# Storing the new convolution state through a TensorE transpose and two contiguous DMAs instead of four strided ones

A Trainium2 kernel in raw Bass, reviewed for correctness before it was run.

## The reference

~~~python
import jax, jax.numpy as jnp
from jax import lax
import numpy as np
D_MODEL = 1024
BATCH = 1
SEQ = 256
DEPTH = 1
DEC_BATCH = 1
DEC_SEQ = 64
PAST_LEN = 512
CHUNK = 64
HEAD_DIM = 64
MIX_DIM = D_MODEL
ATT_DIM = MIX_DIM // 2
N_HEADS = ATT_DIM // HEAD_DIM
N_KV_HEADS = max(1, N_HEADS // 4)
Q_PER_KV = N_HEADS // N_KV_HEADS
KV_DIM = N_KV_HEADS * HEAD_DIM
CONV_DIM = MIX_DIM - ATT_DIM
CONV_W = 3
WINDOW = 128
WIN_CHUNKS = WINDOW // CHUNK
IN_DIM = ATT_DIM + 2 * KV_DIM + 3 * CONV_DIM
SPLITS = (ATT_DIM, ATT_DIM + KV_DIM, ATT_DIM + 2 * KV_DIM,
          ATT_DIM + 2 * KV_DIM + CONV_DIM, ATT_DIM + 2 * KV_DIM + 2 * CONV_DIM)
N_EXPERTS = 32
TOP_K = 4
D_FF = D_MODEL
SWIGLU_LIMIT = 7.0
SWIGLU_ALPHA = 1.702
ROW_BLOCK = 128
EPS = 1e-6
NEG = -1e30
kernel_name = 'hybrid_swa_sink_shortconv_moe_stream_step'
def _rms(x, g):
    xf = x.astype(jnp.float32)
    y = xf * lax.rsqrt(jnp.mean(xf * xf, axis=-1, keepdims=True) + EPS)
    return (y * g.astype(jnp.float32)).astype(x.dtype)
def _project(xn, w_in, q_g, k_g):
    q, k, v, bg, cg, hc = jnp.split(xn @ w_in, SPLITS, axis=-1)
    lead = xn.shape[:-1]
    q = _rms(q.reshape(*lead, N_HEADS, HEAD_DIM), q_g)
    k = _rms(k.reshape(*lead, N_KV_HEADS, HEAD_DIM), k_g)
    v = v.reshape(*lead, N_KV_HEADS, HEAD_DIM)
    return q, k, v, bg, cg * hc
def _sink_attention(q, k, v, key_valid, sinks):
    s = jnp.einsum('...qhgd,...khd->...hgqk', q, k).astype(jnp.float32) * (HEAD_DIM ** -0.5)
    if key_valid is not None:
        s = jnp.where(key_valid[..., None, None, None, :], s, NEG)
    sink = jnp.broadcast_to(sinks.astype(jnp.float32).reshape(N_KV_HEADS, Q_PER_KV, 1, 1),
                            s.shape[:-1] + (1,))
    p = jax.nn.softmax(jnp.concatenate([s, sink], axis=-1), axis=-1)[..., :-1]
    return jnp.einsum('...hgqk,...khd->...qhgd', p.astype(v.dtype), v)
def _window_attention_prompt(q, k, v, sinks):
    b, s = q.shape[0], q.shape[1]
    nc = s // CHUNK
    qb = q.reshape(b, nc, CHUNK, N_KV_HEADS, Q_PER_KV, HEAD_DIM)
    def band(t):
        tc = jnp.pad(t, ((0, 0), (WINDOW, 0), (0, 0), (0, 0))).reshape(
            b, nc + WIN_CHUNKS, CHUNK, N_KV_HEADS, HEAD_DIM)
        return jnp.concatenate([tc[:, i:i + nc] for i in range(WIN_CHUNKS + 1)], axis=2)
    key_pos = (jnp.arange(nc)[:, None] * CHUNK - WINDOW
               + jnp.arange((WIN_CHUNKS + 1) * CHUNK)[None, :])
    o = _sink_attention(qb, band(k), band(v), key_pos >= 0, sinks)
    return o.reshape(b, s, ATT_DIM)
def _window_attention_sample(q, k_ctx, v_ctx, sinks):
    b, s = q.shape[0], q.shape[1]
    qb = q.reshape(b, s, N_KV_HEADS, Q_PER_KV, HEAD_DIM)
    o = _sink_attention(qb, k_ctx, v_ctx, None, sinks)
    return o.reshape(b, s, ATT_DIM)
def _causal_conv(u_ctx, w):
    n = u_ctx.shape[1] - (CONV_W - 1)
    y = u_ctx[:, 0:n] * w[0]
    for j in range(1, CONV_W):
        y = y + u_ctx[:, j:j + n] * w[j]
    return y
def _moe(x2d, w_router, b_router, w_gu, b_gu, w_down, b_down):
    t, d = x2d.shape
    logits = (x2d @ w_router).astype(jnp.float32) + b_router.astype(jnp.float32)
    top_logits, top_idx = lax.top_k(logits, TOP_K)
    gates = jax.nn.softmax(top_logits, axis=-1)
    tk = t * TOP_K
    flat_e = top_idx.reshape(tk)
    order = jnp.argsort(flat_e, stable=True)
    sorted_e = flat_e[order]
    counts = jnp.bincount(flat_e, length=N_EXPERTS)
    padded = (counts + ROW_BLOCK - 1) // ROW_BLOCK * ROW_BLOCK
    pad_ends = jnp.cumsum(padded)
    pad_starts = pad_ends - padded
    starts = jnp.cumsum(counts) - counts
    dest = pad_starts[sorted_e] + (jnp.arange(tk) - starts[sorted_e])
    n_blocks = -(-tk // ROW_BLOCK) + N_EXPERTS
    rows = n_blocks * ROW_BLOCK
    row_token = jnp.zeros((rows,), jnp.int32).at[dest].set((order // TOP_K).astype(jnp.int32))
    row_gate = jnp.zeros((rows,), jnp.float32).at[dest].set(gates.reshape(tk)[order])
    block_e = jnp.minimum(jnp.searchsorted(pad_ends, jnp.arange(n_blocks) * ROW_BLOCK, side='right'),
                          N_EXPERTS - 1)
    xb = x2d[row_token].reshape(n_blocks, ROW_BLOCK, d)
    def expert_block(args):
        xe, e = args
        gu = xe @ w_gu[e] + b_gu[e]
        g, u = gu[:, :D_FF], gu[:, D_FF:]
        g = jnp.minimum(g, SWIGLU_LIMIT)
        u = jnp.clip(u, -SWIGLU_LIMIT, SWIGLU_LIMIT)
        h = (u + 1) * (g * jax.nn.sigmoid(SWIGLU_ALPHA * g))
        return h @ w_down[e] + b_down[e]
    yb = lax.map(expert_block, (xb, block_e))
    yrows = yb.reshape(rows, d) * row_gate[:, None].astype(yb.dtype)
    return jnp.zeros_like(x2d).at[row_token].add(yrows)
def _merge_and_ffn(x, att, conv_out, w_out, norm2_g, w_router, b_router, w_gu, b_gu, w_down, b_down):
    h = x + jnp.concatenate([att, conv_out], axis=-1) @ w_out
    hn = _rms(h, norm2_g)
    ff = _moe(hn.reshape(-1, D_MODEL), w_router, b_router, w_gu, b_gu, w_down, b_down)
    return h + ff.reshape(h.shape)
def setup_inputs(seed: int = 0) -> dict:
    key = jax.random.key(seed)
    ks = jax.random.split(key, 19)
    win_cache = min(WINDOW, PAST_LEN)
    def nrm(k, shape, scale=1.0):
        return jax.random.normal(k, shape, jnp.float32) * scale
    return {
        'x_prompt': nrm(ks[0], (BATCH, SEQ, D_MODEL)),
        'x_sample': nrm(ks[1], (DEC_BATCH, DEC_SEQ, D_MODEL)),
        'cache_k': nrm(ks[2], (DEPTH, DEC_BATCH, win_cache, N_KV_HEADS, HEAD_DIM)),
        'cache_v': nrm(ks[3], (DEPTH, DEC_BATCH, win_cache, N_KV_HEADS, HEAD_DIM)),
        'state_conv': nrm(ks[4], (DEPTH, DEC_BATCH, CONV_W - 1, CONV_DIM)),
        'norm1_g': 1.0 + nrm(ks[5], (DEPTH, D_MODEL), 0.1),
        'w_in': nrm(ks[6], (DEPTH, D_MODEL, IN_DIM), D_MODEL ** -0.5),
        'q_norm_g': 1.0 + nrm(ks[7], (DEPTH, HEAD_DIM), 0.1),
        'k_norm_g': 1.0 + nrm(ks[8], (DEPTH, HEAD_DIM), 0.1),
        'sinks': nrm(ks[9], (DEPTH, N_HEADS), 1.0),
        'conv_w': nrm(ks[10], (DEPTH, CONV_W, CONV_DIM), CONV_W ** -0.5),
        'w_out': nrm(ks[11], (DEPTH, MIX_DIM, D_MODEL), MIX_DIM ** -0.5),
        'norm2_g': 1.0 + nrm(ks[12], (DEPTH, D_MODEL), 0.1),
        'w_router': nrm(ks[13], (DEPTH, D_MODEL, N_EXPERTS), D_MODEL ** -0.5),
        'b_router': nrm(ks[14], (DEPTH, N_EXPERTS), 0.01),
        'w_gu': nrm(ks[15], (DEPTH, N_EXPERTS, D_MODEL, 2 * D_FF), D_MODEL ** -0.5),
        'b_gu': nrm(ks[16], (DEPTH, N_EXPERTS, 2 * D_FF), 0.01),
        'w_down': nrm(ks[17], (DEPTH, N_EXPERTS, D_FF, D_MODEL), D_FF ** -0.5),
        'b_down': nrm(ks[18], (DEPTH, N_EXPERTS, D_MODEL), 0.01),
    }
def reference(x_prompt, x_sample, cache_k, cache_v, state_conv, norm1_g, w_in, q_norm_g, k_norm_g,
              sinks, conv_w, w_out, norm2_g, w_router, b_router, w_gu, b_gu, w_down, b_down):
    win_cache = cache_k.shape[2]
    hp, hs = x_prompt, x_sample
    kp_l, vp_l, cp_l, ks_l, vs_l, cs_l = [], [], [], [], [], []
    for l in range(DEPTH):
        moe_w = (w_router[l], b_router[l], w_gu[l], b_gu[l], w_down[l], b_down[l])
        q, k, v, bg, u = _project(_rms(hp, norm1_g[l]), w_in[l], q_norm_g[l], k_norm_g[l])
        att = _window_attention_prompt(q, k, v, sinks[l])
        cv = _causal_conv(jnp.pad(u, ((0, 0), (CONV_W - 1, 0), (0, 0))), conv_w[l])
        hp = _merge_and_ffn(hp, att, bg * cv, w_out[l], norm2_g[l], *moe_w)
        kp_l.append(k[:, -WINDOW:])
        vp_l.append(v[:, -WINDOW:])
        cp_l.append(u[:, -(CONV_W - 1):])
        q, k, v, bg, u = _project(_rms(hs, norm1_g[l]), w_in[l], q_norm_g[l], k_norm_g[l])
        k_ctx = jnp.concatenate([cache_k[l], k], axis=1)
        v_ctx = jnp.concatenate([cache_v[l], v], axis=1)
        att = _window_attention_sample(q, k_ctx, v_ctx, sinks[l])
        u_ctx = jnp.concatenate([state_conv[l], u], axis=1)
        cv = _causal_conv(u_ctx, conv_w[l])
        hs = _merge_and_ffn(hs, att, bg * cv, w_out[l], norm2_g[l], *moe_w)
        ks_l.append(k_ctx[:, -win_cache:])
        vs_l.append(v_ctx[:, -win_cache:])
        cs_l.append(u_ctx[:, -(CONV_W - 1):])
    return (hp, hs, jnp.stack(kp_l), jnp.stack(vp_l), jnp.stack(cp_l),
            jnp.stack(ks_l), jnp.stack(vs_l), jnp.stack(cs_l))
_drawn_inputs = setup_inputs
def setup_inputs(seed=0):
    import zlib
    import numpy as np
    out = dict(_drawn_inputs(seed))
    spreads = {}
    factors = {'q_norm_g': 2.719, 'sinks': 8.0, 'b_gu': 8.0, 'b_down': 8.0}
    for name, (base, spread) in spreads.items():
        noise = np.random.default_rng([zlib.crc32(name.encode()), seed]).standard_normal(out[name].shape)
        drawn = base * np.exp(spread * noise) if base else spread * noise
        out[name] = __import__('jax').numpy.asarray(drawn.astype(out[name].dtype))
    for name, factor in factors.items():
        out[name] = (out[name] * factor).astype(out[name].dtype)
    return out
~~~

## The kernel before

This version passed the check below.

Parts that the change does not touch are left out, as marked.

~~~python
import itertools
from contextlib import ExitStack
import concourse.bass as bass
from concourse import mybir
ALU = mybir.AluOpType
ACT = mybir.ActivationFunctionType
AX = mybir.AxisListType
F32 = mybir.dt.float32
F32R = mybir.dt.float32r
I32 = mybir.dt.int32
P = 128
CHUNK = 64
HEAD_DIM = 64
TOP_K = 4
EPS = 1e-6
LIMIT = 7.0
ALPHA = 1.702
CAP = 64
NO_LOGIT = 3.0e38
def hybrid_layer_kernel(nc, x_prompt, x_sample, cache_k, cache_v, state_conv, norm1_g, w_in, q_norm_g,
                        k_norm_g, sinks, conv_w, w_out, norm2_g, w_router, b_router, w_gu, b_gu,
                        w_down, b_down, y_prompt, y_sample, new_k_prompt, new_v_prompt,
                        new_conv_prompt, new_k_sample, new_v_sample, new_conv_sample):
    SEQ, D = x_prompt.shape[1:]
    DEC = x_sample.shape[1]
    IN_DIM = w_in.shape[2]
    NH = sinks.shape[1]
    NKV = cache_k.shape[3]
    KV = NKV * HEAD_DIM
    ATT = NH * HEAD_DIM
    CONV = conv_w.shape[2]
    CW = conv_w.shape[1]
    WIN = cache_k.shape[2]
    NE = w_router.shape[2]
    FF = w_down.shape[2]
    KT = D // P
    FT = FF // P
    CT = CONV // P
    TOK = SEQ + DEC
    NT = 3
    TT = [(0, P), (P, P), (2 * P, DEC)]
    HALF = D // 2
    QT = ATT // P
    NCH = TOK // CHUNK
    SAMPLE = NCH - 1
    MIX = (ATT + CONV) // P
    QKV = ATT + 2 * KV
    PAIRS = NE // 2
    ROUNDS = -(-TOK // CAP)
    FLAT = 2 * FF
    GUC, DNC = KT, FT * D // FLAT
    CH = GUC + DNC
    FPC = FLAT // D
    RING = 16
# ... lines 55 to 58 left out
    with ctx:
        def sb(name, shape, dt=F32):
            return ctx.enter_context(nc.sbuf_tensor(name, shape, dt))
        class Region:
            def __init__(self, name, size):
                sb(name, [P, size // 4])
                self.base = nc.sbuf_base - size
                self.size, self.name = size, name
                self.at = 0
            def put(self, name, *shape, dt=F32, at=None, rows=P):
                size = 4
                for d in shape:
# ... lines 71 to 73 left out
                self.at = at + -(-size // 32) * 32
                return nc.alloc_sbuf_tensor_at(name, [rows, *shape], dt, offset=self.base + at)
        def sem(name):
            return ctx.enter_context(nc.semaphore(name))
        ps = ctx.enter_context(nc.psum_tensor("ps", [P, 8, 512], F32))
        V_CONV, V_QG, V_KG = 0, CW * CT, CW * CT + 1
        V_STATE = V_KG + 1
        V_G2 = V_STATE + (CW - 1) * CT
        NV = V_G2 + KT
        UW = SEQ + DEC + 2 * (CW - 1)
        SLOT = FLAT * 4
        ring_region = Region("ring_region", (RING + 1) * SLOT)
        ring = ring_region.put("ring", RING, FLAT)
        FREE_SLOTS = 2
        w_qkv = ring_region.put("w_qkv", KT, QKV, at=FREE_SLOTS * SLOT)
        QKV_SLOTS = ring_region.at // SLOT
        w_chc = ring_region.put("w_chc", KT, 2 * CONV)
        w_b = ring_region.put("w_b", KT, CONV)
        BCH_SLOTS = ring_region.at // SLOT
        w_o = ring_region.put("w_o", MIX, D)
        mix_02 = ring_region.put("mix_02", MIX, P + DEC)
        uT = ring_region.put("uT", CT, UW)
        mix_1 = ring_region.put("mix_1", MIX, P)
        MIX_AT = [(mix_02, 0), (mix_1, 0), (mix_02, P)]
# ... lines 98 to 103 left out
        gu_sb = work_region.put("gu_sb", FLAT)
        b_dn = work_region.put("b_dn", D, rows=NE)
        b_dn_room = work_region.put("b_dn_room", D, at=work_region.at - D * 4)
        gu_chunk = work_region.put("gu_chunk", FLAT, at=2 * KT * 2 * CAP * 4)
# ... lines 108 to 116 left out
        ohT = work_region.put("ohT", NT * P, dt=F32R)
        gatesT = work_region.put("gatesT", NT * P, rows=NE)
        gatesT_room = work_region.put("gatesT_room", 512, at=work_region.at - NT * P * 4)
        ge = work_region.put("ge", FT, 2 * CAP, at=8192)
# ... lines 121 to 126 left out
        cv_nat = work_region.put("cv_nat", KV)
        vec_rows = work_region.put("vec_rows", P, rows=NV)
        xnT = work_region.put("xnT", KT, TOK, at=8192)
        w_rt = work_region.put("w_rt", KT, NE)
# ... lines 131 to 133 left out
        c_sb = work_region.put("c_sb", TOK)
        probsT = work_region.put("probsT", 2, 512, at=28672)
        qk_sq = work_region.put("qk_sq", 1 + QT, TOK, at=32768)
        junk = work_region.put("junk", D, at=28672)
        hT_short = work_region.put("hT_short", KT, DEC, at=16384)
        hT = work_region.put("hT", KT, P, at=8192)
        ident = sb("ident", [P, P])
        const_region = Region("const_region", 4 * P * 4)
        ones = const_region.put("ones", P)
        before = const_region.put("before", P)
        head_ones = const_region.put("head_ones", P)
        ckT = const_region.put("ckT", P)
        pieces_chunk = [b_dn_room[:, 0:512], b_dn_room[:, 512:D], gatesT_room[:, :],
                        const_region.put("const_room", 512, at=0)[:, :]]
        fold = sb("fold", [P, NE])
        row_ids = sb("row_ids", [P, CAP])
        eps = sb("eps", [P, 1])
        vec = sb("vec", [P, NV])
        u_last = sb("u_last", [P, 2, CT, CW - 1])
        sink_row = sb("sink_row", [P, NH])
        sink = sb("sink", [P, NH // 2])
        b_rt = sb("b_rt", [P, NE])
        g2 = sb("g2", [P, KT])
        b_guT = sb("b_guT", [P, NE, 2 * FT])
        g1 = sb("g1", [P, KT])
        x = sb("x", [P, NT, D])
        hn = sb("hn", [P, NT, D])
        qk_room = qk_sq[:, :, :].rearrange("p a t -> p (a t)")
        probs = qk_room[:, 0:4 * 256].rearrange("p (b k) -> p b k", b=4)
        cv = qk_room[:, 4 * 256:4 * 256 + UW - (CW - 1)]
        smx = sb("smx", [P, 8, 4])
        st = sb("st", [P, 4, NT])
        lg = sb("lg", [P, NT, NE])
        top8 = sb("top8", [P, NT, 8])
        left = sb("left", [P, NT, NE])
        sel = sb("sel", [P, NT, NE])
        neg_top = sb("neg_top", [P, NT])
        gates = sb("gates", [P, NT, NE])
        gsum = sb("gsum", [P, NT])
        rank = sb("rank", [P, NT, NE])
        counts = sb("counts", [P, NE], I32)
        most = sb("most", [P, 1])
        most_i = sb("most_i", [P, 1], I32)
        gate_row = sb("gate_row", [P, 1])
        x_in = [sem(f"x_in{t}") for t in range(NT)]
        wqkv_in = [sem(f"wqkv_in{k}") for k in range(KT // 2)]
        g1_in, warm, wch_in, wb_in, wo_in = sem("g1_in"), sem("warm"), sem("wch_in"), sem("wb_in"), sem("wo_in")
        first_marked = sem("first_marked")
        b_down_in, sink_in, router_in = sem("b_down_in"), sem("sink_in"), sem("router_in")
        vec_in, bias_in, ck_in, cv_in = (sem(n) for n in ("vec_in", "bias_in", "ck_in", "cv_in"))
        chunk_in = [sem(f"chunk_in{q}") for q in range(RING)]
        gu_in, halves_in = sem("gu_in"), sem("halves_in")
        early_in, late_in, pieces_in = sem("early_in"), sem("late_in"), sem("pieces_in")
        chunk_used = sem("chunk_used")
        kv_stored = sem("kv_stored")
        y_stored = sem("y_stored")
        zeroed, consts, eps_set, heads_set = sem("zeroed"), sem("consts"), sem("eps_set"), sem("heads_set")
        router_set, conv_pad = sem("router_set"), sem("conv_pad")
        x_sumsq, x_std, x_rstd, x_scaled = (sem(n) for n in ("x_sumsq", "x_std", "x_rstd", "x_scaled"))
        vec_turned, vec_ready = sem("vec_turned"), sem("vec_ready")
        x_turned, xnT_ready = sem("x_turned"), sem("xnT_ready")
        qk_done, qk_squared, head_ss, head_std, head_rstd, qk_ready = (sem(n) for n in (
            "qk_done", "qk_squared", "head_ss", "head_std", "head_rstd", "qk_ready"))
        v_done, v_ready = sem("v_done"), sem("v_ready")
        u_kept, conv_stored, wo_used = sem("u_kept"), sem("conv_stored"), sem("wo_used")
        bch_done, c_copied, u_ready, cv_step, conv_mixed = (sem(n) for n in (
            "bch_done", "c_copied", "u_ready", "cv_step", "conv_mixed"))
        sink_set, scores_done, smx_step, smx_neg, exp_done, probs_ready = (sem(n) for n in (
            "sink_set", "scores_done", "smx_step", "smx_neg", "exp_done", "probs_ready"))
        probs_turned, probsT_ready, att_done, att_mixed = (sem(n) for n in (
            "probs_turned", "probsT_ready", "att_done", "att_mixed"))
        k_turned, k_out_ready = sem("k_turned"), sem("k_out_ready")
        out_done, h_ready, h_sumsq, h_std, h_rstd, hn_ready = (sem(n) for n in (
            "out_done", "h_ready", "h_sumsq", "h_std", "h_rstd", "hn_ready"))
        h_turned, hT_ready, logits_done = sem("h_turned"), sem("hT_ready"), sem("logits_done")
        fold_set, parts_done, parts_copied = sem("fold_set"), sem("parts_done"), sem("parts_copied")
        router_scaled, counted = sem("router_scaled"), sem("counted")
        route, top_ready, gexp_done, sel_ready, ranked, rank_ready = (sem(n) for n in (
            "route", "top_ready", "gexp_done", "sel_ready", "ranked", "rank_ready"))
        counts_ready = sem("counts_ready")
        rows_moved, round_set = sem("rows_moved"), sem("round_set")
        gates_turned, gatesT_ready = sem("gates_turned"), sem("gatesT_ready")
        oh_ready, ohg_step, ohg_ready, oh_turned, gate_ready, ohT_ready = (sem(n) for n in (
            "oh_ready", "ohg_step", "ohg_ready", "oh_turned", "gate_ready", "ohT_ready"))
# ... lines 218 to 221 left out
        g_copied, u_copied, gu_turned = sem("g_copied"), sem("u_copied"), sem("gu_turned")
        g_biased, g_ready, u_biased, u_clipped, sig_ready, gs_ready, he_ready = (sem(n) for n in (
            "g_biased", "g_ready", "u_biased", "u_clipped", "sig_ready", "gs_ready", "he_ready"))
        yh_ready, yl_ready = sem("yh_ready"), sem("yl_ready")
        scattered, last_but_one, added, y_ready = (sem(n) for n in ("scattered", "last_but_one", "added", "y_ready"))
        rows_joined = sem("rows_joined")
        left_out = [sem(f"left_out{t}") for t in range(NT)]
        right_out = [sem(f"right_out{t}") for t in range(NT)]
        B_VEC = 2
        XT_BANK = [(0, 1), (2, 3), (4,)]
        QK_BANK = [5, 7, 4, 0, 1]
        V_BANK = 2
        SS_BANK = [6, 3]
        BCH_BANK = [3, 4, 5]
        SC = ps[:, 6:8, :].rearrange("p a (b k) -> p (a b) k", b=2)
        PT = ps[:, 0:2, :]
        AO = ps[:, 2, 0:256]
        KO = ps[:, 2, 256:512].rearrange("p (a n) -> p a n", a=2)
        OUT_BANK = [(3, 4), (5, 6)]
        OUT_LAST = [ps[0:DEC, 7, :], ps[DEC:2 * DEC, 2, :]]
        NTH_TILE = (0, 2, 1)
        LG_PARTS = [ps[:, bank, 0:P] for bank in (3, 6, 4)]
        LG = [ps[:, bank, P:P + NE] for bank in (3, 6, 4)]
        RK = ps[:, 7, 0:2 * NE].rearrange("p (t e) -> p t e", t=2)
        RK_LAST = ps[:, 2, 0:NE].unsqueeze(1)
        COUNTS = ps[:, 7, 2 * NE:3 * NE]
        TURNED = ps[:, 0:2, :].rearrange("p a (k t) -> p (a k) t", t=P)
        TURNED_SHORT = ps[:, 0, :].rearrange("p (k t) -> p k t", t=DEC)
        TURNED_HALF = [ps[:, bank, :].rearrange("p (k t) -> p k t", t=P) for bank in (1, 0)]
        def gu_banks(j):
            return ps[:, 0:4, :] if j == 0 else ps[:, 4:8, :]
        def by_feature(banks):
            return banks.rearrange("p a n -> p (a n)").rearrange("p (a f c) -> p a f c", a=2, c=2 * CAP)
        def gathered_banks(j, half):
            bank = ((4, 5), (6, 3), (2, 3))[min(j, 2)][half]
            return ps[:, bank, :].rearrange("p (k c) -> p k c", c=2 * CAP)
        Y = ps[:, 2:4, :]
        OT = ps[:, 1, :]
        GT = ps[0:NE, 0, 0:NT * P]
        Y_LAST = ps[:, 4:6, :]
        LAST_BANK = [0, 2, 6, 3, 7, 1]
        BIASED = {PAIRS - 4: (2, 3, 4, 5), PAIRS - 3: (0, 1)}
        ADDED_LATE = 2 * NT * (PAIRS - 2) - 2 * NT
        gu_dram = w_gu.rearrange("l e (m p a) f -> (l e) m p (a f)", a=2, p=P)
        dn_dram = w_down.rearrange("l e (m p a) n -> (l e) m p (a n)", a=2 * FPC, p=P)
        IN_USE, ORDER = [], []
# ... lines 268 to 272 left out
        ALL = len(IN_USE)
        EARLY, FINE = 2 * 2 * GUC + 2 * DNC, 4 * GUC + 4
        ORDER[:EARLY] = IN_USE[:EARLY]
        ORDER[ALL - FINE:] = IN_USE[ALL - FINE:]
        EARLY_AT, LATE_AT, PIECES_AT = (1, CH - 1), (NE - 2, 0), (NE - 4, 0)
        HALVES_AT, GU_AT = (1, 3), (1, GUC - 1)
        for at in (EARLY_AT, LATE_AT, PIECES_AT, HALVES_AT, GU_AT):
            ORDER.remove(at)
        RINGED = len(ORDER)
# ... lines 282 to 294 left out
        PLACE = {EARLY_AT: quarters(early_chunk), LATE_AT: quarters(late_chunk), PIECES_AT: pieces_chunk,
                 GU_AT: quarters(gu_chunk), HALVES_AT: [half[:, n, :] for half in halves_chunk for n in range(2)]}
        LANDED = {GU_AT: (gu_in, 16), HALVES_AT: (halves_in, 2 * 16), EARLY_AT: (early_in, 16), LATE_AT: (late_in, 16), PIECES_AT: (pieces_in, 3 * 16)}
        N_LANDED = [0] * RING
# ... lines 299 to 341 left out
        def _(sp):
# ... lines 343 to 365 left out
            FIRST_DONE = RING - 2
            for n in range(RING - 2):
# ... lines 368 to 370 left out
                if slot == QKV_SLOTS:
                    for q in range(2 * FF // (4 * P)):
                        sp.dma_start(b_guT[:, :, 4 * q:4 * q + 4],
                                     b_gu[0].rearrange("e (q p a) -> q p e a", p=P, a=4)[q]).then_inc(bias_in, 16)
                    sp.wait_ge(bch_done, 3 * CT)
                if slot == BCH_SLOTS:
                    sp.wait_ge(att_mixed, NCH)
                    sp.wait_ge(conv_mixed, CT)
                    sp.dma_start(early_chunk[:, :], rows_of(*EARLY_AT, 1)).then_inc(early_in, 16)
                    for n2, half in enumerate(halves_chunk):
                        sp.dma_start(half[:, :, :].rearrange("p a n -> p (a n)"),
                                     rows_of(*HALVES_AT, 1)[:, n2 * D:(n2 + 1) * D]).then_inc(halves_in, 16)
                    sp.wait_ge(out_done, 4)
                    sp.wait_ge(u_kept, 2)
                    load(*ORDER[FIRST_DONE], 1, slot_of(FIRST_DONE))
                if BCH_SLOTS <= slot < BCH_SLOTS + MIX // 2 - 1:
# ... lines 387 to 412 left out
            sp.wait_ge(right_out[0], 1)
            sp.wait_ge(right_out[1], 1)
            sp.dma_start(out_rows[:, :, HALF:D], x[:, 0:2, HALF:D]).then_inc(y_stored, 16)
            sp.wait_ge(right_out[2], 1)
            sp.dma_start(y_sample[0, :, HALF:D], x[0:DEC, 2, HALF:D]).then_inc(y_stored, 16)
            def store_again():
                sp.wait_ge(y_ready, 1)
                sp.wait_ge(y_stored, 16 * 5)
                sp.dma_start(out_rows, x[:, 0:2, :]).then_inc(y_stored, 16)
                sp.dma_start(y_sample[0], x[0:DEC, 2, :]).then_inc(y_stored, 16)
                sp.wait_ge(y_stored, 16 * 7)
            def again(n, e):
                sp.wait_ge(chunk_used, n * CH + ALL - CH)
                for c in range(0, CH, 2):
                    load(e, c, 2, c)
            further_rounds(sp, again, at_end=store_again)
            sp.wait_ge(y_stored, 16 * 5)
            sp.wait_ge(kv_stored, 6 * 16)
            sp.wait_ge(conv_stored, 4 * 16)
        @block.gpsimd
        def _(pool):
            pool.memset(ident[:, :], 0.0).then_inc(zeroed, 1)
            pool.memset(ones[:, :], 1.0).then_inc(zeroed, 1)
            pool.wait_ge(zeroed, 2)
            pool.affine_select(out=ident[:, :], in_=ident[:, :], compare_op=ALU.not_equal, fill=1.0,
                               base=0, pattern=[[-1, P]], channel_multiplier=1).then_inc(consts, 1)
            pool.affine_select(out=before[:, :], in_=ones[:, :], compare_op=ALU.is_gt, fill=0.0,
                               base=0, pattern=[[1, P]], channel_multiplier=-1).then_inc(consts, 1)
            pool.iota(row_ids[:, :], pattern=[[1, CAP]], base=1, channel_multiplier=0,
                      allow_small_or_imprecise_dtypes=True).then_inc(consts, 1)
            pool.wait_ge(consts, 3)
            pool.memset(hn[DEC:P, NT - 1, :], 0.0).then_inc(hn_padded, 1)
            roll = WIN - DEC
            rows_of = lambda a: a[0, 0].rearrange("t h d -> t (h d)")
            pool.wait_ge(ck_in, 16)
            pool.dma_start(rows_of(new_k_sample)[0:roll, :], ck_nat[DEC:WIN, :]).then_inc(kv_stored, 16)
            pool.wait_ge(cv_in, 16)
# ... lines 450 to 461 left out
            pool.dma_start(b_dn[:, :], b_down[0]).then_inc(b_down_in, 16)
        @block.tensor
        def _(pe):
            mm = nc.tensor.matmul
            pe.wait_ge(consts, 3)
            def keep_busy(bank, times):
                for i in range(times):
                    mm(ps[:, bank, 0:P], ident[:, :], ident[:, :], start=True, stop=True)
            def turn_x(t):
                _, n = TT[t]
                pe.wait_ge(x_scaled, t + 1)
                per = KT // len(XT_BANK[t])
                for k in range(KT):
                    out = ps[:, XT_BANK[t][k // per], (k % per) * n:(k % per + 1) * n]
                    last = nc.tensor.transpose(out, hn[0:n, t, k:D:KT], ident[0:n, 0:n])
                last.then_inc(x_turned, 1)
            keep_busy(6, 11)
# ... lines 479 to 482 left out
            def turn_vectors():
                pe.wait_ge(xnT_ready, 5)
                pe.wait_ge(vec_in, 16 * 7)
                nc.tensor.transpose(ps[:, B_VEC, 0:NV], vec_rows[:, :], ident[0:NV, 0:NV]).then_inc(vec_turned, 1)
                pe.wait_ge(ck_in, 16)
                nc.tensor.transpose(ps[:, B_VEC, P:2 * P], ck_nat[:, :], ident[:, :]).then_inc(vec_turned, 1)
            def sum_squares(i):
                pe.wait_ge(qk_squared, i + 1)
                if i == 0:
                    pe.wait_ge(heads_set, 3)
                if i >= 2:
                    pe.wait_ge(head_std, i - 1)
                mm(ps[:, SS_BANK[i % 2], 0:TOK], head_ones[:, :], qk_sq[:, i, :], start=True, stop=True
                   ).then_inc(head_ss, 1)
            def project_qk(i, tiles, t0=0, t1=TOK):
                cols = slice(ATT, ATT + KV) if i == 0 else slice((i - 1) * P, i * P)
                for k in tiles:
                    last = mm(ps[:, QK_BANK[i], t0:t1], w_qkv[:, k, cols], xnT[:, k, t0:t1],
                              start=(k == 0 and t0 == 0), stop=(k == KT - 1), skip_group_check=True)
                if k == KT - 1:
                    last.then_inc(qk_done, 1)
# ... lines 504 to 563 left out
            def attend(c):
# ... lines 565 to 572 left out
                for i, (tile, k0, k1) in enumerate(parts):
                    for jp, g in itertools.product(range(2), range(NKV)):
# ... lines 575 to 580 left out
                        last[g] = mm(AO[cols, jp * P:(jp + 1) * P], vals, probsT[k0:k1, tile, b * P:(b + 1) * P],
                                     start=(i == 0 and jp == 0), stop=(i == len(parts) - 1), skip_group_check=True)
                for g in range(NKV):
                    last[g].then_inc(att_done, 1)
            def turn_keys():
                pe.wait_ge(v_ready, 2)
                nc.tensor.transpose(KO[:, 0, :], kT[:, SEQ - WIN:SEQ], ident[:, :])
                nc.tensor.transpose(KO[0:DEC, 1, :], kT[:, SEQ:TOK], ident[:, :]).then_inc(k_turned, 1)
            for n in range(3 * CT):
                j, part = n // 3, n % 3
                if n == 0:
# ... lines 592 to 637 left out
            def turn_h(t, out, tiles=range(KT)):
                _, n = TT[t]
                for i, k in enumerate(tiles):
                    last = nc.tensor.transpose(out[:, i, :], x[0:n, t, k * P:(k + 1) * P], ident[0:n, 0:n])
                last.then_inc(h_turned, 1)
            def logit_parts(t):
# ... lines 644 to 650 left out
            def logits(t):
                _, n = TT[t]
                pe.wait_ge(parts_copied, NTH_TILE.index(t) + 1)
                mm(LG[t][0:n, :], lg_parts[:, 0:n], fold[:, :], start=True, stop=True).then_inc(logits_done, 1)
            def ranks_first():
                pe.wait_ge(sel_ready, 2)
                mm(RK[:, :, :], before[:, :], sel[:, 0:NT:2, :], start=True, stop=False, skip_group_check=True)
                mm(RK[:, 1, :], ones[:, :], sel[:, 0, :], start=False, stop=True, skip_group_check=True
                   ).then_inc(ranked, 1)
                for t in (0, 2):
                    mm(RK_LAST[:, 0, :], ones[:, :], sel[:, t, :], start=(t == 0), stop=False, skip_group_check=True)
            def ranks_last():
                pe.wait_ge(sel_ready, NT)
                mm(RK_LAST[:, 0, :], before[:, :], sel[:, 1, :], start=False, stop=True, skip_group_check=True
                   ).then_inc(ranked, 1)
                for t in range(NT):
                    last = mm(COUNTS, ones[:, :], sel[:, t, :], start=(t == 0), stop=(t == NT - 1),
                              skip_group_check=True)
                last.then_inc(counted, 1)
            def gather(j, half, tiles=range(NT), experts=2, some=slice(None)):
                out = gathered_banks(j, half)
                marks = ohg if j == 1 else oh
                for k in range(half * KT // 2, (half + 1) * KT // 2)[some]:
                    for t in tiles:
                        last = mm(out[:, k % (KT // 2), 0:experts * CAP], hn[:, t, tile_features(k)],
                                  marks[:, t, 0:experts, :].rearrange("p s c -> p (s c)"),
                                  start=(t == 0 and k % (KT // 2) == 0), stop=(t == tiles[-1]), skip_group_check=True)
                return last
            pe.wait_ge(att_mixed, NCH)
            pe.wait_ge(conv_mixed, CT)
            project_out(0, 0)
            project_out(0, 1)
            project_short()
            pe.wait_ge(h_ready, 2)
            turn_h(0, TURNED)
            project_out(1, 0, range(MIX // 2))
            pe.wait_ge(router_scaled, 1)
            pe.wait_ge(fold_set, 4)
            pe.wait_ge(hT_ready, 1)
            logit_parts(0)
            project_out(1, 0, range(MIX // 2, MIX - 2))
            logits(0)
            project_out(1, 0, range(MIX - 2, MIX))
            pe.wait_ge(h_ready, 4)
            turn_h(2, TURNED_SHORT)
            project_out(1, 1, range(2))
            pe.wait_ge(hT_ready, 2)
# ... lines 698 to 724 left out
            def turn_gates():
                pe.wait_ge(rank_ready, 1)
                for t in range(NT):
                    last = nc.tensor.transpose(GT[:, t * P:(t + 1) * P], gates[:, t, :], ident[:, :])
                last.then_inc(gates_turned, 1)
            def landed(j, e, c):
# ... lines 731 to 758 left out
            def turn_gu(told, banks):
                for part, copied in enumerate((g_copied, u_copied)):
                    pe.wait_ge(copied, told)
                    for f in range(FT):
                        last = nc.tensor.transpose(by_feature(banks)[:, part, f, :], gu_sb[:, features(part, f)],
                                                   ident[:, :])
                    last.then_inc(gu_turned, 1)
            def turn_oh(told):
                pe.wait_ge(ohg_ready, told)
                for t in range(NT):
                    last = nc.tensor.transpose(OT[:, t * P:(t + 1) * P], ohg[:, t, :, :].rearrange("p s c -> p (s c)"),
                                               ident[:, :])
                last.then_inc(oh_turned, 1)
            def scatter(j, u):
                t, half = u // 2, u % 2
                cols = slice(half * HALF, (half + 1) * HALF)
                for y in (y_hi, y_lo):
                    last = mm(ps[:, half, :], ohT[:, t * P:(t + 1) * P], y[:, cols],
                              start=(y is y_hi), stop=(y is y_lo and u not in BIASED.get(j, ())),
                              skip_group_check=True)
                if u in BIASED.get(j, ()):
                    last = mm(ps[:, half, :], gatesT[:, t * P:(t + 1) * P], b_dn[:, cols], start=False, stop=True,
                              skip_group_check=True)
                last.then_inc(scattered, 1)
            IN_LOOP, PER_LOOP = range(2, PAIRS - 2), 2 * 2 * CH
# ... lines 784 to 792 left out
            ARRIVALS = sorted({LANDED[at][1] for j in IN_LOOP[:2] for at in chunks_of(j)})
            GROWING = ([(value, 2) for value in range(1, 6)] + [(value, 2 * 2 * NT) for value in range(2, 2 * 2 * NT + 1, 2)]
# ... lines 795 to 890 left out
            L = PAIRS - 1
# ... lines 892 to 936 left out
            def again(n, e):
# ... lines 938 to 944 left out
                GU = gu_banks(PAIRS)
# ... lines 946 to 978 left out
        def _(act):
            A = nc.scalar.activation
            rows = vec_rows
            act.dma_start(g1[:, :], norm1_g.rearrange("l (p k) -> (l p) k", p=P)).then_inc(g1_in, 16)
            act.wait_ge(eps_set, 1)
            A(smx[:, 0, 0:1], eps[:, :], ACT.Sqrt).then_inc(warm, 1)
            act.dma_start(rows[V_CONV:V_CONV + CW * CT, :],
                           conv_w.rearrange("l w (c p) -> (l w c) p", p=P)).then_inc(vec_in, 16)
            for g in range(2):
                half = slice(g * HEAD_DIM, (g + 1) * HEAD_DIM)
                act.dma_start(rows[V_QG:V_QG + 1, half], q_norm_g).then_inc(vec_in, 16)
                act.dma_start(rows[V_KG:V_KG + 1, half], k_norm_g).then_inc(vec_in, 16)
            act.dma_start(rows[V_STATE:V_G2, :],
                           state_conv.rearrange("l b r (c p) -> (l b r c) p", p=P)).then_inc(vec_in, 16)
            act.dma_start(rows[V_G2:NV, :], norm2_g.rearrange("l (k p) -> (l k) p", p=P)).then_inc(vec_in, 16)
            for t, (_, n) in enumerate(TT):
                act.wait_ge(x_in[t], 16)
# ... lines 996 to 1012 left out
            act.wait_ge(v_done, 1)
            nc.scalar.copy(v_nat[:, 0:2, :].rearrange("p t n -> p (t n)"), ps[:, V_BANK, 0:2 * P]).then_inc(v_ready, 1)
            nc.scalar.copy(v_nat[0:DEC, 2, :], ps[0:DEC, V_BANK, 2 * P:3 * P]).then_inc(v_ready, 1)
            root_head(QT)
            def exps(c):
# ... lines 1018 to 1023 left out
            def copy_probsT(c):
# ... lines 1025 to 1028 left out
                lo = min(P, off + n)
                last = nc.scalar.copy(probsT[0:lo, 0, :], PT[0:lo, 0, :])
                if off + n > P:
                    last = nc.scalar.copy(probsT[0:off + n - P, 1, :], PT[0:off + n - P, 1, :])
                last.then_inc(probsT_ready, 1)
            for n in range(3 * CT):
                if n % 3 == 0:
                    act.wait_ge(bch_done, n + 1)
                    if n:
                        act.wait_ge(u_ready, n // 3)
                    nc.scalar.copy(c_sb[:, :], ps[:, BCH_BANK[0], 0:TOK]).then_inc(c_copied, 1)
                if n % 2 == 0:
                    if n // 2 >= 1:
                        copy_probsT(n // 2 - 1)
                    if n // 2 < NCH:
                        exps(n // 2)
                elif n == 1:
                    act.wait_ge(k_turned, 1)
                    nc.scalar.copy(k_out[:, 0, :], KO[:, 0, :]).then_inc(k_out_ready, 1)
                    nc.scalar.copy(k_out[0:DEC, 1, :], KO[0:DEC, 1, :]).then_inc(k_out_ready, 1)
            act.wait_ge(u_ready, CT)
            for s, at in enumerate((SEQ, UW - (CW - 1))):
                nc.scalar.copy(u_last[:, s, :, :], uT[:, :, at:at + CW - 1]).then_inc(u_kept, 1)
            act.wait_ge(u_kept, 2)
            for s, rows in enumerate((new_conv_prompt, new_conv_sample)):
                for r in range(CW - 1):
                    act.dma_start(rows[0, 0, r].rearrange("(c p) -> p c", p=P), u_last[:, s, :, r],
                                  allow_slow_non_contiguous=True).then_inc(conv_stored, 16)
            def square_h(t):
                _, n = TT[t]
                nth = NTH_TILE.index(t)
                act.wait_ge(h_ready, 2 * (nth + 1))
                if nth:
                    act.wait_ge(h_sumsq, nth)
                A(hn[0:n, t, :], x[0:n, t, :], ACT.Square, accum_out=st[0:n, 0, t:t + 1]).then_inc(h_sumsq, 1)
            def root_h(t):
                _, n = TT[t]
                act.wait_ge(h_sumsq, NTH_TILE.index(t) + 1)
                A(st[0:n, 1, t:t + 1], st[0:n, 0, t:t + 1], ACT.Sqrt, bias=eps[0:n, :], scale=1.0 / D
                  ).then_inc(h_std, 1)
            def scale_h(t):
                _, n = TT[t]
                act.wait_ge(h_rstd, NTH_TILE.index(t) + 1)
                A(hn[0:n, t, :], x[0:n, t, :], ACT.Copy, scale=st[0:n, 2, t:t + 1]).then_inc(hn_ready, 1)
            def copy_parts(t):
                _, n = TT[t]
                nth = NTH_TILE.index(t)
                act.wait_ge(parts_done, 4 * (nth + 1))
                if nth:
                    act.wait_ge(logits_done, nth)
                nc.scalar.copy(lg_parts[:, 0:n], LG_PARTS[t][:, 0:n]).then_inc(parts_copied, 1)
            square_h(0)
            act.wait_ge(h_turned, 1)
            nc.scalar.copy(hT[:, :, :], TURNED).then_inc(hT_ready, 1)
            root_h(0)
            scale_h(0)
# ... lines 1085 to 1087 left out
            act.wait_ge(h_turned, 2)
            nc.scalar.copy(hT_short[:, :, :], TURNED_SHORT).then_inc(hT_ready, 1)
            scale_h(2)
            copy_parts(2)
            act.wait_ge(h_turned, 3)
            nc.scalar.copy(hT[:, 0:KT // 2, :], TURNED_HALF[0]).then_inc(hT_ready, 1)
            square_h(1)
            copy_parts(1)
# ... lines 1096 to 1101 left out
            def copy_g(banks):
                nc.scalar.copy(gu_sb[:, 0:FF], banks[:, 0:2, :].rearrange("p a n -> p (a n)")).then_inc(g_copied, 1)
            def sigmoid(told, j):
                act.wait_ge(g_ready, told)
                A(xT[j % 2][:, :, :], ge[:, :, :], ACT.Sigmoid, scale=ALPHA).then_inc(sig_ready, 1)
            def scale_y(told, rows):
                act.wait_ge(gate_ready, told)
                A(y_hi[:, :], rows.rearrange("p a n -> p (a n)"), ACT.Copy, scale=gate_row[:, 0:1]
                  ).then_inc(yh_ready, 1)
            exp_gates()
            for j in range(PAIRS):
# ... lines 1113 to 1118 left out
                if j == PAIRS - 2:
                    act.wait_ge(gates_turned, 1)
                    nc.scalar.copy(gatesT[:, :], GT).then_inc(gatesT_ready, 1)
                act.wait_ge(chunk_used, used_up_to(2 * j + 1, GUC - 1))
                if j >= 1:
# ... lines 1124 to 1135 left out
            def copy_out(u, told):
# ... lines 1137 to 1139 left out
                act.wait_ge(scattered, 2 * NT * (PAIRS - 2) + u + 1)
                nc.scalar.copy(x[0:n, t, cols], ps[0:n, LAST_BANK[2 * t + half], :]).then_inc(told, 1)
            copy_out(0, left_out[0])
            copy_out(1, left_out[1])
# ... lines 1144 to 1153 left out
        def _(dve):
            V = nc.vector
# ... lines 1156 to 1162 left out
            for q in range(P // NE):
                part = slice(q * NE, (q + 1) * NE)
                V.tensor_copy(fold[part, :], ident[part, part]).then_inc(fold_set, 1)
            V.memset(gates[DEC:P, NT - 1, :], 0.0).then_inc(router_set, 1)
            V.memset(sel[DEC:P, NT - 1, :], 0.0).then_inc(router_set, 1)
            V.memset(uT[:, :, 0:CW - 1], 0.0).then_inc(conv_pad, 1)
            def scale_x(t):
                _, n = TT[t]
# ... lines 1171 to 1195 left out
            V.tensor_copy(uT[:, :, SEQ + CW - 1:SEQ + 2 * (CW - 1)],
                          vec[:, V_STATE:V_G2].rearrange("p (r c) -> p c r", r=CW - 1)).then_inc(conv_pad, 1)
            for i in range(1 + QT):
                dve.wait_ge(head_std, i + 1)
# ... lines 1200 to 1219 left out
            def softmax(c):
                off, n = key_window(c)
                S = 4 * c
# ... lines 1223 to 1239 left out
            def convolve(j):
# ... lines 1241 to 1253 left out
                W = UW - (CW - 1)
                tap = lambda w: vec[:, V_CONV + w * CT + j:V_CONV + w * CT + j + 1]
                V.tensor_scalar(cv[:, :], uT[:, j, 0:W], tap(0), None, ALU.mult).then_inc(cv_step, 1)
                dve.wait_ge(cv_step, 3 * j + 2)
                V.scalar_tensor_tensor(out=cv[:, :], in0=uT[:, j, 1:1 + W], scalar=tap(1), in1=cv[:, :],
# ... lines 1259 to 1262 left out
            def gate_conv(j):
                dve.wait_ge(bch_done, 3 * j + 3)
                dve.wait_ge(rows_moved, j + 1)
                B = ps[:, BCH_BANK[2], 0:TOK]
# ... lines 1267 to 1397 left out
            def hidden(told, j, to=he):
# ... lines 1399 to 1403 left out
                V.scalar_tensor_tensor(out=to[:, :, :], in0=ue[:, :, :], scalar=1.0, in1=sg[:, :, :],
                                       op0=ALU.add, op1=ALU.mult).then_inc(he_ready, 1)
            def split_yl(told, rows):
                dve.wait_ge(yh_ready, told)
                V.scalar_tensor_tensor(out=y_lo[:, :], in0=rows.rearrange("p a n -> p (a n)"),
# ... lines 1409 to 1522 left out
_INS = ['x_prompt', 'x_sample', 'cache_k', 'cache_v', 'state_conv', 'norm1_g', 'w_in', 'q_norm_g', 'k_norm_g',
        'sinks', 'conv_w', 'w_out', 'norm2_g', 'w_router', 'b_router', 'w_gu', 'b_gu', 'w_down', 'b_down']
_OUTS = [(1, 256, 1024), (1, 64, 1024), (1, 1, 128, 2, 64), (1, 1, 128, 2, 64), (1, 1, 2, 512),
         (1, 1, 128, 2, 64), (1, 1, 128, 2, 64), (1, 1, 2, 512)]
def kernel(**inputs):
# ... lines 1528 to 1533 left out
    for name in _INS:
        a = _np.ascontiguousarray(inputs[name])
        arrays[f"in_{name}_dram"] = a
        args.append(nc.dram_tensor(f"in_{name}_dram", a.shape, _mybir.dt.from_np(a.dtype), kind="ExternalInput").ap())
    for i, shape in enumerate(_OUTS):
        dt = _mybir.dt.from_np(_np.dtype("float32"))
        args.append(nc.dram_tensor(f"out_{i}_dram", shape, dt, kind="ExternalOutput").ap())
# ... lines 1541 to 1544 left out
~~~

## The change

The last two rows of `u` for the prompt and for the sample were stored with four element-strided DMAs taken from a feature-on-partition tile. This version keeps them as `[P, 2, CW - 1, CT]`, turns all 16 columns at once on TensorE into `UO`, a part of PSUM bank 2 that the turned keys used earlier, and copies that to `u_rows`. Two DMAs with 512-byte rows then write `new_conv_prompt` and `new_conv_sample`. The transpose sits at the point where TensorE would otherwise wait for the mixed attention and convolution rows.

~~~diff
--- before.py
+++ after.py
@@ -148,9 +148,11 @@
         fold = sb("fold", [P, NE])
         row_ids = sb("row_ids", [P, CAP])
         eps = sb("eps", [P, 1])
         vec = sb("vec", [P, NV])
-        u_last = sb("u_last", [P, 2, CT, CW - 1])
+        u_last = sb("u_last", [P, 2, CW - 1, CT])
+        U_ROWS = (CW - 1) * CT
+        u_rows = sb("u_rows", [2 * U_ROWS, P])
         sink_row = sb("sink_row", [P, NH])
         sink = sb("sink", [P, NH // 2])
         b_rt = sb("b_rt", [P, NE])
         g2 = sb("g2", [P, KT])
@@ -195,8 +197,9 @@
         qk_done, qk_squared, head_ss, head_std, head_rstd, qk_ready = (sem(n) for n in (
             "qk_done", "qk_squared", "head_ss", "head_std", "head_rstd", "qk_ready"))
         v_done, v_ready = sem("v_done"), sem("v_ready")
         u_kept, conv_stored, wo_used = sem("u_kept"), sem("conv_stored"), sem("wo_used")
+        u_turned, u_rows_ready = sem("u_turned"), sem("u_rows_ready")
         bch_done, c_copied, u_ready, cv_step, conv_mixed = (sem(n) for n in (
             "bch_done", "c_copied", "u_ready", "cv_step", "conv_mixed"))
         sink_set, scores_done, smx_step, smx_neg, exp_done, probs_ready = (sem(n) for n in (
             "sink_set", "scores_done", "smx_step", "smx_neg", "exp_done", "probs_ready"))
@@ -236,8 +239,9 @@
         SC = ps[:, 6:8, :].rearrange("p a (b k) -> p (a b) k", b=2)
         PT = ps[:, 0:2, :]
         AO = ps[:, 2, 0:256]
         KO = ps[:, 2, 256:512].rearrange("p (a n) -> p a n", a=2)
+        UO = ps[0:2 * U_ROWS, 2, 256:256 + P]
         OUT_BANK = [(3, 4), (5, 6)]
         OUT_LAST = [ps[0:DEC, 7, :], ps[DEC:2 * DEC, 2, :]]
         NTH_TILE = (0, 2, 1)
         LG_PARTS = [ps[:, bank, 0:P] for bank in (3, 6, 4)]
@@ -427,9 +431,9 @@
                     load(e, c, 2, c)
             further_rounds(sp, again, at_end=store_again)
             sp.wait_ge(y_stored, 16 * 5)
             sp.wait_ge(kv_stored, 6 * 16)
-            sp.wait_ge(conv_stored, 4 * 16)
+            sp.wait_ge(conv_stored, 2 * 16)
         @block.gpsimd
         def _(pool):
             pool.memset(ident[:, :], 0.0).then_inc(zeroed, 1)
             pool.memset(ones[:, :], 1.0).then_inc(zeroed, 1)
@@ -675,8 +679,11 @@
                         last = mm(out[:, k % (KT // 2), 0:experts * CAP], hn[:, t, tile_features(k)],
                                   marks[:, t, 0:experts, :].rearrange("p s c -> p (s c)"),
                                   start=(t == 0 and k % (KT // 2) == 0), stop=(t == tiles[-1]), skip_group_check=True)
                 return last
+            pe.wait_ge(u_kept, 2)
+            nc.tensor.transpose(UO, u_last[:, :, :, :].rearrange("p s r c -> p (s r c)"), ident[:, :]
+                                ).then_inc(u_turned, 1)
             pe.wait_ge(att_mixed, NCH)
             pe.wait_ge(conv_mixed, CT)
             project_out(0, 0)
             project_out(0, 1)
@@ -1047,14 +1054,16 @@
                     nc.scalar.copy(k_out[:, 0, :], KO[:, 0, :]).then_inc(k_out_ready, 1)
                     nc.scalar.copy(k_out[0:DEC, 1, :], KO[0:DEC, 1, :]).then_inc(k_out_ready, 1)
             act.wait_ge(u_ready, CT)
             for s, at in enumerate((SEQ, UW - (CW - 1))):
-                nc.scalar.copy(u_last[:, s, :, :], uT[:, :, at:at + CW - 1]).then_inc(u_kept, 1)
-            act.wait_ge(u_kept, 2)
+                nc.scalar.copy(u_last[:, s, :, :].rearrange("p r c -> p c r"), uT[:, :, at:at + CW - 1]
+                               ).then_inc(u_kept, 1)
+            act.wait_ge(u_turned, 1)
+            nc.scalar.copy(u_rows[:, :], UO).then_inc(u_rows_ready, 1)
+            act.wait_ge(u_rows_ready, 1)
             for s, rows in enumerate((new_conv_prompt, new_conv_sample)):
-                for r in range(CW - 1):
-                    act.dma_start(rows[0, 0, r].rearrange("(c p) -> p c", p=P), u_last[:, s, :, r],
-                                  allow_slow_non_contiguous=True).then_inc(conv_stored, 16)
+                act.dma_start(rows[0, 0].rearrange("r (c p) -> (r c) p", p=P),
+                              u_rows[s * U_ROWS:(s + 1) * U_ROWS, :]).then_inc(conv_stored, 16)
             def square_h(t):
                 _, n = TT[t]
                 nth = NTH_TILE.index(t)
                 act.wait_ge(h_ready, 2 * (nth + 1))
~~~

## The check

The check is the build for the chip, then a run in the instruction-level simulator with its race detector on. The run must end, and the outputs must be finite and agree with the reference within bounds. The ways it can end:

A. it passes
B. a data race: two accesses to the same memory (SBUF, PSUM or DRAM) that nothing orders, a PSUM bank conflict among them
C. a semaphore race: a wait that different increments can meet, or an increment or clear that is not ordered with a wait and can change what the wait sees
D. deadlock or hang: instructions wait on each other for ever, whether the build finds the cycle, the simulator stops, or the run times out
E. NaN or inf turns up in an output or on the way
F. wrong values: finite, but they differ from the reference by more than the check allows
G. a read of memory that was never written or still holds another tile's data, or an access out of bounds
H. the build refuses the kernel: no space, an operand or instruction that the hardware rules do not allow, or a check of the builder such as low-precision accumulation
I. the chip stops the program with an error

## The review, before the run

Layout. CT = 4 and CW - 1 = 2, so `U_ROWS` = 8. The copy into `u_last[:, s, :, :].rearrange("p r c -> p c r")` has shape [128, 4, 2], the same as `uT[:, :, at:at + CW - 1]`. Flattened "p (s r c)", column 8s + 4r + c becomes row 8s + 4r + c of `UO`. The DRAM view "r (c p) -> (r c) p" has row 4r + c and element p. The values therefore land where the reference wants them.

Transpose operands. The input is [128, 16], `ident` is [128, 128] and the output is [16, 128] in fp32. All 16 columns are written before `pe.wait_ge(u_kept, 2)` passes, so there is no uninitialised read. The zeroing of accumulate bits in bank 2 comes after the last attention group has been issued, so no open group is hurt.

Semaphores. `u_kept` gets two increments from ScalarE, and SP and TensorE both wait for 2. `u_turned` and `u_rows_ready` go 0 to 1 once. `conv_stored` gets two DMAs of 16, matching `2 * 16` at the end.

Deadlock. ScalarE waits for `u_turned` after its loop, and TensorE waits for `u_kept` after all twelve projections. `u_ready` at CT needs those projections, `c_copied` and the work ahead of it in VectorE's program, none of which waits for the transpose. No cycle is visible.

Later uses of bank 2. `project_short` writes partitions 64 to 127 of bank 2 while nothing shown orders it after the ScalarE read of `UO`. That read covers partitions 0 to 15, so the quadrants differ. It is also separated in time by two full `project_out` calls. `RK_LAST` and the gathers come after ScalarE results such as `parts_copied`, so they follow the `UO` read.

SBUF. `u_rows` reserves 512 bytes on every partition. The ring region takes 139264 bytes, and the visible separate tensors take about 32.5 KB. The work region must reach at least 39168 bytes, because `qk_sq` starts at 32768 and is 6400 long. That sums to about 211000 of roughly 212992 usable bytes. It fits if the hidden size is near that minimum, and would not fit at 40960.

Earlier use of the same columns. `KO` was read by ScalarE at n == 1. `u_kept` comes later in ScalarE's order, so the reuse of those columns is ordered.

Least trusted place: the transpose into bank 2 before `pe.wait_ge(att_mixed, NCH)`. `AO = ps[:, 2, 0:256]` is in the same bank and holds the last chunk's attention output until its consumer raises `att_mixed` to 5. `UO` is partitions 0 to 15 of bank 2, columns 256 to 383. The columns are disjoint. However, the Trainium skill's PSUM page says that two engines collide on a bank and 32-partition quadrant whatever the addresses. The first half of `AO` lies in that quadrant.

The only new guard is `u_kept`. ScalarE raises it after `copy_probsT(4)` at n = 10 and `u_ready` at 4. `probsT_ready` from that same copy is what lets `attend(4)` run. While TensorE does `attend(4)`, ScalarE can finish its two tiny copies. TensorE can then go straight from `attend(4)` to the transpose, just as the other engine starts reading `AO`.

Only one thing would order the two: the last `AO` read standing before the last `u_ready` in VectorE's program. `u_ready` number 4 belongs to the multiply of `convolve(3)`, which needs projection n = 10. The last mix waits for `attend(4)`, which is naturally later. That code is hidden, but the likely order leaves the pair unordered. Moving the transpose below the `att_mixed` wait would have closed it.

Chances: A 0.33, B 0.49, C 0.02, D 0.03, E 0.01, F 0.03, G 0.01, H 0.07, I 0.01.

Forecast: B

## The result

The version failed with a data race.

~~~text
PsumBankConflict: PSUM bank conflict (core 0): DVE READ(ps) and the earlier PE WRITE(ps) both use PSUM bank 2, partitions 0-31, and nothing orders them: the earlier instruction is PE instruction #308 and engine DVE is only synchronized with PE instructions through #307. Two engines may not access one 2048-byte PSUM bank within the same 32-partition quadrant at the same time, reads included and whether or not their bytes overlap (here partitions 0-15 on PE and 0-127 on DVE): the bank is one single-ported RAM per partition and the hardware does not arbitrate. On trn2 the NEFF runs to completion and NRT reports TRAINIUM_NC_ERROR_TYPE_PSUM_COLLISION (NRT_EXEC_COMPLETED_WITH_ERR, code 1004), a colliding read can return corrupted data and a colliding Activation or DVE write is mostly dropped; measured for every pairing of a PE write, an Activation read or write and a DVE read or write in one block, clean across quadrants and across banks. Order the two with a semaphore wait, or put them on different banks. (neuron-cc's scheduler fences such pairs, in a pass concourse does not run; Tile serializes the accesses to each PSUM bank.)
Prior Instruction I-1094 :  PE Matmult wait:S[u_kept]>=2 out=[dt.float32@ps_set+1280:[[4096, 16], [1, 128]]] in=[dt.float32@ident_set:[[128, 128], [1, 128]], dt.float32@u_last_set:[[16, 128], [1, 16]]] start_tensor_calc=True stop_tensor_calc=True is_transpose=True tile_size=(128, 32) tile_position=(0, 0)  update:S[u_turned]++1
Current Instruction I-3220 : DVE TensorCopy wait:S[att_done]>=10 out=[dt.float32@mix_02_54_set+128:[[1536, 128], [192, 4], [1, 64]]] in=[dt.float32@ps_set+1024:[[4096, 128], [1, 256]]]  update:S[att_mixed]++1
~~~

## The repair

A later version passed the same check. Against the failing version:

~~~diff
--- before.py
+++ after.py
@@ -234,19 +234,19 @@
         XT_BANK = [(0, 1), (2, 3), (4,)]
         QK_BANK = [5, 7, 4, 0, 1]
         V_BANK = 2
         SS_BANK = [6, 3]
         BCH_BANK = [3, 4, 5]
         SC = ps[:, 6:8, :].rearrange("p a (b k) -> p (a b) k", b=2)
         PT = ps[:, 0:2, :]
         AO = ps[:, 2, 0:256]
         KO = ps[:, 2, 256:512].rearrange("p (a n) -> p a n", a=2)
-        UO = ps[0:2 * U_ROWS, 2, 256:256 + P]
+        UO = ps[0:2 * U_ROWS, 0, 0:P]
         OUT_BANK = [(3, 4), (5, 6)]
         OUT_LAST = [ps[0:DEC, 7, :], ps[DEC:2 * DEC, 2, :]]
         NTH_TILE = (0, 2, 1)
         LG_PARTS = [ps[:, bank, 0:P] for bank in (3, 6, 4)]
         LG = [ps[:, bank, P:P + NE] for bank in (3, 6, 4)]
         RK = ps[:, 7, 0:2 * NE].rearrange("p (t e) -> p t e", t=2)
         RK_LAST = ps[:, 2, 0:NE].unsqueeze(1)
         COUNTS = ps[:, 7, 2 * NE:3 * NE]
         TURNED = ps[:, 0:2, :].rearrange("p a (k t) -> p (a k) t", t=P)
@@ -683,18 +683,19 @@
             pe.wait_ge(u_kept, 2)
             nc.tensor.transpose(UO, u_last[:, :, :, :].rearrange("p s r c -> p (s r c)"), ident[:, :]
                                 ).then_inc(u_turned, 1)
             pe.wait_ge(att_mixed, NCH)
             pe.wait_ge(conv_mixed, CT)
             project_out(0, 0)
             project_out(0, 1)
             project_short()
             pe.wait_ge(h_ready, 2)
+            pe.wait_ge(u_rows_ready, 1)
             turn_h(0, TURNED)
             project_out(1, 0, range(MIX // 2))
             pe.wait_ge(router_scaled, 1)
             pe.wait_ge(fold_set, 4)
             pe.wait_ge(hT_ready, 1)
             logit_parts(0)
             project_out(1, 0, range(MIX // 2, MIX - 2))
             logits(0)
             project_out(1, 0, range(MIX - 2, MIX))
~~~

## Which parts matter

Each of these was run through the same check:

- only the part of the repair at lines 243 to 243 (from `UO = ps[0:2 * U_ROWS, 2, 256:256 + P]`) of the failing version: failed with a data race ("PsumBankConflict: PSUM bank conflict (core 0): PE WRITE(ps) and the earlier Activation READ(ps) both use PSUM bank 0, partitions 0-31, and nothing orders them: the earlier instruction is Activation instruction #69 and engine PE is only synchronized with Activation instructions through #68. Two engines may not access one 2048-byte PSUM bank within the same 32-partition quadrant at the same time, reads included and whether or not their bytes overlap (here partitions 0-15 on Activation and 0-127 on PE): the bank is one single-ported RAM per partition and th")
- only the part of the repair at lines 692 to 692 (from `turn_h(0, TURNED)`) of the failing version: failed with a data race, as before

## Why

The fault is where and when the new transpose writes. `UO = ps[0:2 * U_ROWS, 2, 256:256 + P]` puts it in PSUM bank 2, partitions 0 to 15. `AO = ps[:, 2, 0:256]` is in the same bank on all 128 partitions, so both use the quadrant of partitions 0 to 31. Their columns are disjoint, but the bank-conflict rule goes by bank and quadrant.

The addresses in the message agree. The banks are 512 fp32 wide, so bank 2 starts at element 1024. The VectorE read is at `ps_set+1024`, which is `AO`. The TensorE write is at `ps_set+1280`, which is `UO`, 256 columns further on.

The order of events is as follows. `attend(c)` ends with one `att_done` increment for each of the 2 groups, so over `NCH` = 5 chunks the tenth belongs to the last chunk. VectorE's copy out of `AO` waits for `S[att_done]>=10`, and it raises `att_mixed` when it is done.

The only wait added before the transpose is `pe.wait_ge(u_kept, 2)`. ScalarE raises `u_kept` after `act.wait_ge(u_ready, CT)`, and nothing in that chain covers the last `AO` read. The wait that does cover it, `pe.wait_ge(att_mixed, NCH)`, is the next TensorE line below the transpose.

So neither direction is ordered. The transpose does not wait for the read, and the read does not wait for the transpose. The message says this as PE instruction #308 against a VectorE that is synchronised "only … through #307". It also lists the transpose as the earlier instruction. In that run TensorE therefore reached it before VectorE's last read, which it could not have done had `u_kept` depended on that read.

The repair has two parts, and the runs show that both are needed.

The first moves `UO` to `ps[0:2 * U_ROWS, 0, 0:P]`, away from `AO`. In the lines shown, bank 0's previous user is `PT`. ScalarE reads it in `copy_probsT`, for the last time at n == 10, before it makes the `u_kept` copies. The existing `u_kept` wait thus puts the transpose after that read.

The move alone fails, because `TURNED` spans banks 0 and 1. `turn_h(0, TURNED)` then writes bank 0 with nothing ordering it after ScalarE's read of `UO`; the run's message fits that pair: Activation instruction #69, a read on partitions 0 to 15 of bank 0, against a TensorE synchronised through #68.

The second part, `pe.wait_ge(u_rows_ready, 1)` before `turn_h(0, TURNED)`, closes that pair, since ScalarE raises `u_rows_ready` with the copy itself. The wait alone fails "as before", because the transpose is still in bank 2 above the `att_mixed` wait.

Together they are a cure and not a silencing: one removes the shared bank and the other adds a real semaphore order. No line of the repair is unrelated to the fault.

A smaller change would leave `UO` in bank 2 and place the transpose below `pe.wait_ge(att_mixed, NCH)`. By the shown lines this also puts ScalarE's read of `UO` after the last `AO` read. It was not run, and bank 2's later users are partly in omitted lines.

The evidence does not settle whether ScalarE's read of `UO` would have been reported against the `AO` read as well, because the result names one conflict.

## On a chip

It would do harm on a chip whenever the two accesses overlap in time: the Trainium skill's PSUM page reports that a TensorE write and a VectorE read on one bank and quadrant raise `PSUM_COLLISION`, disjoint columns included, and that colliding reads mostly return wrong data. The read feeds `mix_02`, so attention values could be corrupted. How often the two would overlap on hardware is not shown.

## The review in hindsight

The forecast was right, and for the right cause. The deciding step was to set aside the disjoint columns ("The columns are disjoint. However, …") and compare bank and quadrant instead. The review then looked for any chain that would order the transpose with the last `AO` read. It found that "The only new guard is `u_kept`" and that `att_mixed` is waited for one line too late.

It also named one way in which the pair could have been ordered, through the last `u_ready` in VectorE's program, and judged that unlikely. The run bears this out.

There are two real flaws, neither decisive. "The first half of `AO` lies in that quadrant" is wrong: `AO` covers all 128 partitions, so a quarter of them lie in partitions 0 to 31. The review also tested only TensorE's write against the `AO` read. ScalarE's own read of `UO` in bank 2, made right after `u_turned`, has no shown order with VectorE's `AO` read either.

## What to carry to other kernels

When a change puts a new PSUM result into spare columns, list every other user of that bank and 32-partition quadrant, and find the wait that orders each with the new write and with its evacuation. Free columns do not rule out a conflict, because the rule is per bank and quadrant. If work is placed above an existing wait to fill idle time, check which buffers that wait was protecting. When the result moves to another bank, check that bank's next writer too: here the move alone only exchanged one conflict for another.
